# A change to a kernel

A Trainium2 kernel in Tile. Each change is traced through the code before it is run; then its result is given, and at the end why.

## The inputs

From the reference program:

~~~python
D_MODEL = 1024
BATCH = 1
SEQ = 2048
DEPTH = 2
N_EVEN = (DEPTH + 1) // 2
N_ODD = DEPTH // 2
DN_ALPHA = (2.0 * DEPTH) ** 0.25
DN_BETA = (8.0 * DEPTH) ** -0.25
RNN_WIDTH = D_MODEL // 2
RNN_HEADS = 8
RNN_HEAD_DIM = RNN_WIDTH // RNN_HEADS
CONV_WIDTH = 4
RG_C = 8.0
MLA_HEADS = 8
MLA_NOPE = 64
MLA_ROPE = 32
MLA_V = 64
MLA_Q_RANK = D_MODEL // 4
MLA_KV_RANK = D_MODEL // 8
MLA_WIDTH = MLA_HEADS * MLA_V
ROPE_THETA = 10000.0
Q_BLOCK = 128
AB_WIDTH = RNN_WIDTH + MLA_WIDTH
AB_IN = RNN_WIDTH + AB_WIDTH + MLA_Q_RANK + MLA_KV_RANK + MLA_ROPE
SSD_INNER = 2 * D_MODEL
SSD_HEAD_DIM = 64
SSD_HEADS = SSD_INNER // SSD_HEAD_DIM
SSD_GROUPS = 4
SSD_STATE = 128
SSD_CHUNK = 128
SSD_CONV_DIM = SSD_INNER + 2 * SSD_GROUPS * SSD_STATE
SSD_IN = SSD_INNER + SSD_CONV_DIM + SSD_HEADS
kernel_name = "hybrid_rglru_mla_ssd_deepnorm"
~~~

The reference program's inputs, by name, type and shape:

~~~text
x: float32 [1, 2048, 1024]
positions: int32 [1, 2048]
ab_w_in: float32 [1, 1024, 1952]
ab_conv_w: float32 [1, 4, 512]
ab_conv_b: float32 [1, 512]
ab_gate_a_w: float32 [1, 8, 64, 64]
ab_gate_a_b: float32 [1, 512]
ab_gate_x_w: float32 [1, 8, 64, 64]
ab_gate_x_b: float32 [1, 512]
ab_lambda: float32 [1, 512]
mla_q_norm: float32 [1, 256]
mla_kv_norm: float32 [1, 128]
mla_w_uq: float32 [1, 256, 768]
mla_w_ukv: float32 [1, 128, 1024]
ab_w_out: float32 [1, 1024, 1024]
ab_ln_g: float32 [1, 1024]
ab_ln_b: float32 [1, 1024]
ssd_w_in: float32 [1, 1024, 5152]
ssd_conv_w: float32 [1, 4, 3072]
ssd_conv_b: float32 [1, 3072]
ssd_dt_bias: float32 [1, 32]
ssd_a_log: float32 [1, 32]
ssd_d: float32 [1, 32]
ssd_norm: float32 [1, 2048]
ssd_w_out: float32 [1, 2048, 1024]
ssd_ln_g: float32 [1, 1024]
ssd_ln_b: float32 [1, 1024]
~~~

## The kernel

This version passes the check below. Parts that the changes do not touch are left out, as marked.

~~~python
import math
from contextlib import ExitStack
import concourse.bass as bass
import concourse.tile as tile
from concourse import mybir
F32 = mybir.dt.float32
F32R = mybir.dt.float32r
I32 = mybir.dt.int32
AF = mybir.ActivationFunctionType
ALU = mybir.AluOpType
AX = mybir.AxisListType
P = 128
SEQ = 2048
DM = 1024
CH = 512
NCH = SEQ // CH
KB = DM // P
NT = SEQ // P
ALPHA = (2.0 * 2) ** 0.25
NEG = -2.0 ** 100
SCALE = 96 ** -0.5
C_ID, C_TRI, C_ONE = 0, 128, 256
C_FREQ, C_PH, C_TURN = 384, 416, 448
# ... lines 24 to 30 stand in the diff
VB = 2
SP, F1, F2 = 4, 6, 3
VISITS = ([(t, (0,)) for t in range(F1 + F2)] + [(t, (1,)) for t in range(F1 + F2)]
          + [(t, (0, 1)) for t in range(F1 + F2, NT)])
XS = (2, 3, 6, 7, 8, 9, 4, 5, 0, 1)
class K:
    def __init__(self, tc, A, out, dbg=None):
        self.tc, self.nc, self.A, self.out, self.dbg = tc, tc.nc, A, out, dbg or {}
        self.defer = []
        self.unit = 0
    def later(self, lag, fn):
        self.defer.append((self.unit + lag, fn))
    def tick(self):
        self.unit += 1
        while True:
            due = [d for d in self.defer if d[0] <= self.unit]
            if not due:
                return
            d = due[0]
            self.defer.remove(d)
            d[1]()
    def flush(self):
        while self.defer:
            self.tick()
    def flush_of(self, *names):
        while True:
# ... lines 57 to 61 left out
    def load_at(self, at, slot, src, lag=3, eng=None, rows=None):
        nc, box = self.nc, []
        eng = eng or (nc.vector, nc.gpsimd)
        def read():
            st = self.stp.tile([P, 1024], F32, tag="st", name="st")
            nc.sync.dma_start(out=st, in_=src)
            box.append(st)
        def split():
            dst = self.W[:, slot] if isinstance(slot, int) else slot
            hi, lo = dst[:, 0:1024], dst[:, 1024:2048]
            if rows is not None:
                for k in range(2):
                    h, w = slice(512 * k, 512 * k + 512), rows[:, k:k + 1]
                    nc.scalar.activation(out=hi[:, h], in_=box[0][:, h], func=AF.Copy, scale=w)
                    nc.vector.scalar_tensor_tensor(out=lo[:, h], in0=box[0][:, h], scalar=w, in1=hi[:, h].bitcast(F32),
                                                   op0=ALU.mult, op1=ALU.subtract)
                return
            if eng[0] is nc.vector:
                nc.scalar.copy(hi, box[0])
            else:
                nc.gpsimd.tensor_scalar(out=hi, in0=box[0], scalar1=1.0, scalar2=0.0, op0=ALU.mult, op1=ALU.add)
            for k in range(2):
                h = slice(512 * k, 512 * k + 512)
                self.lo(eng[k], lo[:, h], box[0][:, h], hi[:, h])
        self.later(at + lag, split)
        if at:
            self.later(at, read)
# ... lines 89 to 91 left out
        return self.pp.tile([P, 512], F32, tag="ps", name="ps")
    def lo(self, eng, out, src, hi):
        eng.tensor_tensor(out=out, in0=src, in1=hi.bitcast(F32), op=ALU.subtract)
    def mm3(self, ps, terms):
        n = len(terms)
        for i, ((ah, al), (bh, bl)) in enumerate(terms):
            if i and i % 4 == 0:
                self.tick()
            self.nc.tensor.matmul(ps, ah, bh, start=(i == 0), stop=False)
            self.nc.tensor.matmul(ps, ah, bl, start=False, stop=False)
            self.nc.tensor.matmul(ps, al, bh, start=False, stop=(i == n - 1))
    def load_w(self, slot, src):
        nc = self.nc
        st = self.stp.tile([P, 1024], F32, tag="st", name="st")
        nc.sync.dma_start(out=st, in_=src)
        hi, lo = self.W[:, slot, 0:1024], self.W[:, slot, 1024:2048]
        nc.scalar.copy(hi, st)
        self.lo(nc.gpsimd, lo, st, hi)
    def ktile(self, idx):
        i = idx % self.nring
        t = self.ring[:, i, :] if i < 10 else self.W[:, (i - 10) // 2, (i % 2) * 1024:(i % 2) * 1024 + 1024]
        return t[:, 0:512], t[:, 512:1024]
    def run(self):
        nc, tc, A = self.nc, self.tc, self.A
        with ExitStack() as ctx:
            dp = ctx.enter_context(tc.tile_pool(name="dram", bufs=1, space=bass.MemoryType.DRAM))
            core = ctx.enter_context(tc.tile_pool(name="core", bufs=1))
            ctx.enter_context(tc.manual_schedule())
            self.W = core.tile([P, 10, 2048], F32R, name="W")
            self.core = core
            self.stp = ctx.enter_context(tc.tile_pool(name="stp", bufs=2))
# ... lines 123 to 129 left out
            D = self.D = {}
            D["y0"] = dp.tile([NT, P, KB, P], F32, name="d_y0")
            D["sg"] = dp.tile([4, P, SEQ], F32, name="d_sg")
            D["kr"] = dp.tile([NCH, P, 2, 512], F32R, name="d_kr")
            D["q"] = dp.tile([8, NCH, P, 512], F32, name="d_q")
            D["k"] = dp.tile([4, NCH, P, 2, 512], F32R, name="d_k")
            D["x1"] = dp.tile([SEQ, DM], F32, name="d_x1")
            D["x1T"] = dp.tile([NCH, P, KB, 2, 512], F32R, name="d_x1T")
            D["li"] = dp.tile([len(GROUPS), 512], F32, name="d_li")
            D["cs"] = dp.tile([NT, 32, P], F32, name="d_cs")
            D["tab"] = dp.tile([NCH, 4, P, 4, 5, 8], F32, name="d_tab")
            D["y1"] = dp.tile([NT, P, 16, P], F32, name="d_y1")
            self.pp = ctx.enter_context(tc.tile_pool(name="ps", bufs=8, space=bass.MemoryType.PSUM))
# ... lines 143 to 163 left out
    def xdma(self, c, kp):
        if kp in (0, 2) or self.xall:
            st = self.xsp.tile([P, 2, 512], F32, tag="xs", name="xs", bufs=1 + self.xall)
        else:
            st = self.stp.tile([P, 2, 512], F32, tag="st", name="st")
        self.nc.sync.dma_start(out=st, in_=self.A["xT"][c % NCH, :, 2 * kp:2 * kp + 2, :])
        return st
    def xsplit(self, c, kp, st):
        nc = self.nc
        for j in range(2):
            hi, lo = self.xk(c, 2 * kp + j)
            (nc.vector.tensor_copy if j and kp == 3 else nc.scalar.copy)(hi, st[:, j])
            self.lo(nc.vector if j else nc.gpsimd, lo, st[:, j], hi)
    def xk(self, c, kb):
        return self.ktile(self.xbase + c * KB + kb)
    def wblk(self, slot, kb):
        w = self.W[:, slot, :]
        return w[:, kb * 128:kb * 128 + 128], w[:, 1024 + kb * 128:1024 + kb * 128 + 128]
    def layer0(self):
        nc, tc, A = self.nc, self.tc, self.A
# ... lines 184 to 205 left out
        with ExitStack() as c2:
            self.at = c2.enter_context(tc.tile_pool(name="at", bufs=1))
            self.prp = lambda: c2.enter_context(tc.tile_pool(name="pr", bufs=2))
            self.phase_attn()
            self.flush()
    def chunk_units(self, c, units, more, done=0):
        nxt = {}
        for u, fn in enumerate(units):
# ... lines 214 to 219 left out
            fn()
# ... lines 221 to 223 left out
    def phase_a1(self):
        nc, A, p, v = self.nc, self.A, self.a1, self.nc.vector
        wab = p.tile([P, 4, 2, 2, 128], F32R, name="wab")
        gst = [p.tile([P, 2, 512], F32, tag="aa", name="aa", bufs=2)[:, 0] for _ in range(2)]
        for st in gst:
            nc.gpsimd.memset(st, 0.0)
        ws = self.stp.tile([P, 1024], F32, tag="st", name="st")
        xs = [p.tile([P, 2, 512], F32, tag=k, name=k, bufs=2) for k in ("xc", "r", "ig", "hh")]
        for kp in range(4):
            if kp < 2:
                nc.sync.dma_start(out=ws[:, 512 * kp:512 * kp + 512], in_=A["wA"][0][:, 512 * kp:512 * kp + 512])
            nc.sync.dma_start(out=xs[kp], in_=A["xT"][0, :, 2 * kp:2 * kp + 2, :])
        for kp in range(4):
            if kp < 2:
                hi, lo = (self.W[:, 2, 1024 * i + 512 * kp:1024 * i + 512 * kp + 512] for i in range(2))
                nc.scalar.copy(hi, ws[:, 512 * kp:512 * kp + 512])
                self.lo(v, lo, ws[:, 512 * kp:512 * kp + 512], hi)
            self.xsplit(0, kp, xs[kp])
        self.load_w(3, A["wA"][1])
# ... lines 243 to 264 left out
        def load_gates():
            for n, nm in enumerate(("rga", "rgx")):
                st = gst[n].rearrange("p (k n) -> p k n", k=4)
                nc.scalar.copy(wab[:, :, n, 0, :], st)
                self.lo(v, wab[:, :, n, 1, :], st, wab[:, :, n, 0, :])
        self.later(GT, load_gates)
        def mask():
            nc.scalar.copy(self.im[:, 0], self.ident)
            nc.scalar.copy(self.im[:, 1], ns)
# ... lines 274 to 278 left out
        def pair(c, q):
# ... lines 280 to 283 left out
            def conv(j, ps):
# ... lines 285 to 289 left out
                nc.scalar.activation(out=o, in_=ps, func=AF.Identity, scale=w(3), bias=v0[:, V_CB + b:V_CB + b + 1])
                for k in range(3):
                    d = 3 - k
                    for dst, src in ((o[:, d:], ps[:, :512 - d]), (o[:, :d], halo[:, b, k:])):
                        v.scalar_tensor_tensor(out=dst, in0=src, scalar=w(k), in1=dst, op0=ALU.mult, op1=ALU.add)
                v.tensor_copy(halo[:, b], ps[:, 509:512])
                def split():
                    hl = p.tile([P, 2, 512], F32R, tag="hl", name="hl", bufs=2)
                    nc.scalar.copy(hl[:, 0], o)
                    self.lo(v, hl[:, 1], o, hl[:, 0])
                    self.later(GL, lambda: gates(j, hl))
                self.later(2, split)
            def gates(j, hl):
                b = 2 * q + j
                for n, (k, vb) in enumerate((("r", V_BA), ("ig", V_BX))):
                    ps = self.psum()
                    self.mm3(ps, [((wab[:, b, n, 0], wab[:, b, n, 1]), (hl[:, 0], hl[:, 1]))])
# ... lines 307 to 312 left out
            def tail1():
                a, r, ig, xc = (T[k] for k in ("aa", "r", "ig", "xc"))
                for j in range(2):
                    b = 2 * q + j
                    nc.scalar.activation(out=a[:, j], in_=r[:, j], func=AF.Exp, scale=ca[:, b:b + 1])
                for j in range(2):
                    b = 2 * q + j
                    nc.scalar.activation(out=r[:, j], in_=r[:, j], func=AF.Tanh, scale=nca[:, b:b + 1])
                for j in range(2):
                    nc.gpsimd.tensor_tensor(out=ig[:, j], in0=ig[:, j], in1=xc[:, j], op=ALU.mult)
            def tail2():
# ... lines 324 to 326 left out
                for j in range(2):
                    v.scalar_tensor_tensor(out=r[:, j], in0=a[:, j], scalar=1.0, in1=r[:, j],
                                           op0=ALU.add, op1=ALU.mult)
                    nc.gpsimd.tensor_tensor(out=ig[:, j], in0=ig[:, j], in1=r[:, j], op=ALU.mult)
            def tail3():
                a, h, ig, sg = (T[k] for k in ("aa", "hh", "ig", "sg"))
                for j in range(2):
                    b = 2 * q + j
                    v.tensor_tensor_scan(out=h[:, j], data0=a[:, j], data1=ig[:, j],
                                         initial=carry[:, b:b + 1], op0=ALU.mult, op1=ALU.add)
# ... lines 337 to 343 left out
            def unit(j, gate):
                u = q * 4 + gate * 2 + j
                if c == 0 and u < 6:
                    nw = (0, 1, 4, 5, 2, 3, 6, 7)[u + 2]
                    self.load_at(0, 2 + nw, A["wA"][nw], 2)
                if c == NCH - 1 and u >= 4:
# ... lines 350 to 360 left out
        for c in range(NCH):
            self.chunk_units(c, pair(c, 0) + pair(c, 1), True)
    def load_wc(self, s, at=1):
        nc = self.nc
        box = []
        def read():
            st = self.stp.tile([P, 2, 416], F32, tag="st", name="st")
            nc.sync.dma_start(out=st, in_=self.A["wC"][:, 2 * s:2 * s + 2, :])
            box.append(st)
        def split():
            w = self.W[:, (4, 5, 8, 9)[s], 0:1664].rearrange("p (h k n) -> p h k n", h=2, k=2)
            nc.scalar.copy(w[:, 0], box[0])
            for k, eng in enumerate((nc.vector, nc.gpsimd)):
                self.lo(eng, w[:, 1, k], box[0][:, k], w[:, 0, k])
        self.later(at + 2, split)
        self.later(at, read)
    def wc(self, kb):
        w = self.W[:, (4, 5, 8, 9)[kb // 2], 0:1664].rearrange("p (h k n) -> p h k n", h=2, k=2)
        return w[:, 0, kb % 2], w[:, 1, kb % 2]
    def a2_gate(self, b, c):
        ps = self.psum()
        self.mm3(ps, [(self.wblk((2, 3, 6, 7)[b], kb), self.xk(c, kb)) for kb in range(KB)])
# ... lines 383 to 387 left out
    def a2_begin(self):
        self.xbase = NCH * KB
# ... lines 390 to 397 left out
        for b in range(4):
            self.a2_first.append(self.a2_gate(b, 0))
            self.tick()
    def phase_a2(self):
        nc, A, p, v0, v = self.nc, self.A, self.a2, self.v0, self.nc.vector
        for b in range(4):
            self.a2_gate_post(b, 0, self.a2_first[b])
        self.cT = [self.ctp.tile([P, 2, 3, 512], F32R, name=f"cT{c}") for c in range(NCH)]
        self.wkv = self.ctp.tile([P, 2, 1024], F32R, name="wkv")
        self.rope = self.ctp.tile([P, NT, 64], F32, name="rope")
        def table():
# ... lines 409 to 415 left out
            v.tensor_tensor(out=k, in0=k, in1=row(C_TURN), op=ALU.add)
            v.tensor_scalar(out=k, in0=k, scalar1=12582912.0, scalar2=None, op0=ALU.add)
            v.tensor_scalar(out=k, in0=k, scalar1=-12582912.0, scalar2=None, op0=ALU.add)
            for cw in (6.28125, 0.0019340515136718750, 1.2556659e-06):
                v.scalar_tensor_tensor(out=ang, in0=k, scalar=-cw, in1=ang, op0=ALU.mult, op1=ALU.add)
            v.tensor_tensor(out=ang, in0=ang, in1=row(C_PH), op=ALU.add)
            v.tensor_scalar(out=ang, in0=ang, scalar1=-3.1415925, scalar2=3.1415925, op0=ALU.max, op1=ALU.min)
            self.later(3, lambda: sines(ang))
        def sines(ang):
# ... lines 425 to 427 left out
            nc.gpsimd.tensor_scalar(out=rope[:, :, 16:32], in0=rope[:, :, 0:16], scalar1=1.0, scalar2=0.0, op0=ALU.mult, op1=ALU.add)
            nc.gpsimd.tensor_scalar(out=rope[:, :, 32:48], in0=rope[:, :, 48:64], scalar1=-1.0, scalar2=0.0, op0=ALU.mult, op1=ALU.add)
# ... lines 430 to 432 left out
        def ctile(c, t):
            ps = self.psum()
            terms = []
            for kb in range(KB):
                hi, lo = self.xk(c, kb)
                terms.append(((hi[:, t * 128:t * 128 + 128], lo[:, t * 128:t * 128 + 128]), self.wc(kb)))
            self.mm3(ps[:, 0:416], terms)
            def post():
# ... lines 441 to 444 left out
                nc.gpsimd.tensor_scalar(out=s[:, 2:3], in0=s[:, 0:1], scalar1=1.0 / 256, scalar2=1e-6, op0=ALU.mult, op1=ALU.add)
                nc.gpsimd.tensor_scalar(out=s[:, 3:4], in0=s[:, 1:2], scalar1=1.0 / 128, scalar2=1e-6, op0=ALU.mult, op1=ALU.add)
                nc.gpsimd.tensor_tensor(out=s[:, 0:2], in0=s[:, 2:4], in1=self.half[:, 0:1].to_broadcast([P, 2]), op=ALU.pow)
                def norm():
                    nc.scalar.activation(out=cn[:, 0:256], in_=ps[:, 0:256], func=AF.Copy, scale=s[:, 0:1])
                    nc.scalar.activation(out=cn[:, 256:384], in_=ps[:, 256:384], func=AF.Copy, scale=s[:, 1:2])
                    nc.scalar.copy(cn[:, 384:416], ps[:, 384:416])
                def turn():
# ... lines 453 to 457 left out
                    v.tensor_tensor(out=cn[:, 384:512].rearrange("p (a b) -> p a b", a=4),
                                    in0=kk[:, 0:1].to_broadcast([P, 4, 32]), in1=kk[:, 1:2].to_broadcast([P, 4, 32]), op=ALU.add)
                self.later(1, norm)
                self.later(3 if c else 5, turn)
                self.later(5 if c else 8, lambda: post2(cn))
            def post2(cn):
# ... lines 464 to 468 left out
                lo = self.cT[c][:, 1, :, t * 128:t * 128 + 128]
                nc.scalar.copy(hi, p3[:, 0:3])
                self.lo(v, lo, p3[:, 0:3], hi)
                kr = self.W[:, 4 + t % 2, 1664:1920].rearrange("p (s n) -> p s n", s=2)
                nc.scalar.copy(kr[:, 0], p3[:, 3])
                self.lo(v, kr[:, 1], p3[:, 3], kr[:, 0])
# ... lines 475 to 477 left out
        for c in range(NCH):
            gs = [lambda b=b: gate(b, c) for b in range(4)] if c else []
            cs = [lambda t=t: ctile(c, t) for t in range(4)]
            self.chunk_units(c, gs + cs if c else [lambda: None] + cs, c + 1 < NCH, 0 if c else DONE)
            if c == 1:
                self.load_scaled(self.wkv[:, 0], self.wkv[:, 1], A["wkv"], v0[:, V_KN:V_KN + 1], 4)
    def load_scaled(self, dst_hi, dst_lo, src, g, lag):
        nc = self.nc
        st = self.stp.tile([P, 1024], F32, tag="st", name="st")
        nc.sync.dma_start(out=st, in_=src)
        def split():
            nc.gpsimd.tensor_scalar(out=st, in0=st, scalar1=g, scalar2=0.0, op0=ALU.mult, op1=ALU.add)
            nc.scalar.copy(dst_hi, st)
            self.lo(nc.gpsimd, dst_lo, st, dst_hi)
        self.later(lag, split)
# ... lines 493 to 495 left out
    def qkv_begin(self):
        nc, A, v = self.nc, self.A, self.nc.vector
        vv = self.W[:, 0:8, :].rearrange("p (a b) (k n) -> p a b k n", b=2, n=128)
        cT = self.cT
        self.cnt = 0
        def vunit(tt):
# ... lines 502 to 506 left out
            def post():
                for b in range(2):
                    hi = vv[:, :, b, tt, 64 * b:64 * b + 64]
                    lo = vv[:, :, b, tt, 64 - 64 * b:128 - 64 * b]
                    nc.scalar.copy(hi, p4[:, :, b])
                    self.lo(v, lo, p4[:, :, b], hi)
            self.later(1, post)
        def kunit(pr, c):
            ps = self.psum()
            self.mm3(ps, [((self.wkv[:, 0, pr * 128:pr * 128 + 128], self.wkv[:, 1, pr * 128:pr * 128 + 128]),
                           (cT[c][:, 0, 2], cT[c][:, 1, 2]))])
            def post():
                hl = self.stage()
                nc.scalar.copy(hl[:, 0], ps)
                self.lo(v, hl[:, 1], ps, hl[:, 0])
                nc.sync.dma_start(out=self.D["k"][pr, c].bitcast(F32), in_=hl.bitcast(F32))
            self.later(1, post)
        for kb in range(2):
            self.load_scaled(self.W[:, 8 + kb, 0:1024], self.W[:, 8 + kb, 1024:2048], A["wq"][:, kb, :],
                             self.v0[:, V_QN + kb:V_QN + kb + 1], 12 + 4 * kb)
        for c in range(NCH):
# ... lines 528 to 534 left out
    def phase_qkv(self):
        nc, p = self.nc, self.a3
        cT, D = self.cT, self.D
        T = {}
        def factors(c):
# ... lines 540 to 543 left out
            for e in range(2):
                nc.scalar.activation(out=t[64 * e:64 * e + 64], in_=pt[0:64], func=AF.Copy, scale=SCALE)
        def qunit(h, c):
            ps = self.psum()
            w = lambda s, kb: self.W[:, 8 + kb, s * 1024 + h * 128:s * 1024 + h * 128 + 128]
            self.mm3(ps, [((w(0, kb), w(1, kb)), (cT[c][:, 0, kb], cT[c][:, 1, kb])) for kb in range(2)])
            def post():
# ... lines 551 to 553 left out
                nc.scalar.activation(out=qf[o], in_=ps[o], func=AF.Copy, scale=SCALE)
# ... lines 555 to 559 left out
        for n, (pr, c, e) in enumerate(GROUPS):
            if n < 8:
                self.attn_kv(n)
            qunit(2 * pr + e, c)
# ... lines 564 to 571 left out
    def load_k(self, pr, kc, e):
        r = slice(64 * e, 64 * e + 64)
        self.nc.sync.dma_start(out=self.ring[r, 4 * e + kc, :].bitcast(F32),
                               in_=self.D["k"][pr, kc, r].bitcast(F32).rearrange("p s n -> p (s n)"))
    def attn_kv(self, i):
        kc, e = divmod(i, 2)
        r = slice(64 - 64 * e, 128 - 64 * e)
        self.nc.sync.dma_start(out=self.ring[r, 4 * e + kc, :].bitcast(F32),
                               in_=self.D["kr"][kc, r].bitcast(F32).rearrange("p s n -> p (s n)"))
        self.load_k(0, kc, e)
    def load_q(self, n):
        pr, c, e = GROUPS[n]
        self.qst[n] = self.stp.tile([P, 512], F32, tag="st", name="st")
        self.nc.sync.dma_start(out=self.qst[n], in_=self.D["q"][2 * pr + e, c])
    def split_q(self, n):
        nc, st, t = self.nc, self.qst.pop(n), self.ring[:, 8 + n % 2, :]
        nc.gpsimd.tensor_scalar(out=t[:, 0:512], in0=st, scalar1=1.0, scalar2=0.0, op0=ALU.mult, op1=ALU.add)
        self.lo(nc.gpsimd, t[:, 512:1024], st, t[:, 0:512])
    def phase_attn(self):
        nc, A, p, v = self.nc, self.A, self.at, self.nc.vector
        vv = self.W[:, 0:8, :].rearrange("p h (k n) -> p h k n", n=128)
        ring, D = self.ring, self.D
        N = len(GROUPS)
        im = self.im
        ptx = p.tile([P, 2, 1024], F32R, name="ptx")
        g, li, y = (p.tile([P, 512], F32, name=k) for k in ("g", "li", "y"))
        half = lambda e: slice(64 * e, 64 * e + 64)
        mx = [p.tile([P, 12], F32, name=f"mx{i}") for i in range(6)]
        sms = [p.tile([P, 8], F32, name=f"ls{i}") for i in range(4)]
        prp = self.prp()
        prob, sums, accs = {}, {}, {}
        ready, flow = [], []
        def scores(n, i):
# ... lines 605 to 611 stand in the diff
            ls = sums[n]
            def bank(kc):
                nw = 512 if kc < c else 128 * (i + 1)
                ps = self.psum()
                k = ring[:, 4 * e + kc, :]
                nc.tensor.matmul(ps[:, 0:nw], qh, k[:, 0:nw], start=True, stop=False)
                nc.tensor.matmul(ps[:, 0:nw], qh, k[:, 512:512 + nw], start=False, stop=False)
                nc.tensor.matmul(ps[:, 0:nw], ql, k[:, 0:nw], start=False, stop=kc < c)
# ... lines 620 to 631 stand in the diff
                        trans()
                    prob[n] = prp.tile([P, 7424], F32, tag="pr", name="pr")
                ps, nw = banks[b]
# ... lines 635 to 641 stand in the diff
            def total():
                if c:
# ... lines 644 to 652 stand in the diff
            i0 = max(0, kb - 4 * c)
            ps = self.psum()
            for i in range(i0, 4):
                o = 512 * c * i + 64 * i * (i + 1) + kb * 128
                nc.tensor.transpose(ps[:, i * 128:i * 128 + 128], prob[n][:, o:o + 128], self.ident)
            self.cnt += 1
            k = self.cnt % 6
            hl = self.W[:, 8 + k // 2, k % 2 * 1024:k % 2 * 1024 + 1024] if k < 4 else ptx[:, k - 4]
            hl = hl.rearrange("p (s n) -> p s n", s=2)
            w = slice(128 * i0, 512)
            self.later(TL, lambda: nc.scalar.copy(hl[:, 0, w], ps[:, w]))
            self.later(TL + 1, lambda: self.lo(v, hl[:, 1, w], ps[:, w], hl[:, 0, w]))
            flow.append((n, kb, hl, w))
            if kb == 4 * c + 3:
                prob[n] = None
            if len(flow) > LAG:
                pv()
            self.tick()
        def pv():
            n, kb, hl, w = flow.pop(0)
            pr, c, e = GROUPS[n]
# ... lines 674 to 679 stand in the diff
            for s in range(2):
                nc.tensor.matmul(acc[:, w], vv[:, 2 * pr + e, kb], hl[:, s, w],
                                 start=(kb == 0 and s == 0), stop=(kb == nkb - 1 and s == 1))
            if kb == nkb - 1:
                r, o = half(e), half(1 - e)
                def copy():
                    nc.scalar.copy(y[r], acc[o])
                    nc.gpsimd.tensor_tensor(out=g[r], in0=g[r], in1=li[r], op=ALU.mult)
                def add():
                    v.tensor_tensor(out=y[r], in0=y[r], in1=acc[r], op=ALU.add)
# ... lines 690 to 700 stand in the diff
            for i, s in enumerate(su):
                s()
                self.tick()
                if i == 1 and n + 1 < N:
                    self.split_q(n + 1)
                if i == 2 and n + 2 < N:
                    self.load_q(n + 2)
# ... lines 708 to 735 stand in the diff
            else:
# ... lines 737 to 744 stand in the diff
            self.tick()
        for hf in range(2):
            self.out0_mm(ps[hf], 0, hf, 4, 8)
            self.tick()
    def out0_load(self, tt):
        self.nc.sync.dma_start(out=self.ring[:, 6 + tt % 4, :].bitcast(F32),
                               in_=self.D["y0"][tt].rearrange("p k n -> p (k n)"))
    def out0_split(self, tt):
        nc, r = self.nc, 2 * (tt % 3)
        src = self.ring[:, 6 + tt % 4, :].bitcast(F32)
        nc.scalar.copy(self.ring[:, r, :], src)
        for k, eng in enumerate((nc.vector, nc.gpsimd)):
            h = slice(512 * k, 512 * k + 512)
            self.lo(eng, self.ring[:, r + 1, h], src[:, h], self.ring[:, r, h])
    def out0_mm(self, ps, tt, half, k0, k1):
        r, n0 = 2 * (tt % 3), half * 512
        for kb in range(k0, k1):
            ah, al = (self.ring[:, r + s, kb * 128:kb * 128 + 128] for s in range(2))
            bh, bl = self.W[:, kb, n0:n0 + 512], self.W[:, kb, 1024 + n0:1536 + n0]
            self.nc.tensor.matmul(ps, ah, bh, start=(kb == 0), stop=False)
            self.nc.tensor.matmul(ps, ah, bl, start=False, stop=False)
            self.nc.tensor.matmul(ps, al, bh, start=False, stop=(kb == KB - 1))
    def phase_out0(self, p):
        nc, A, D = self.nc, self.A, self.D
        gb = p.tile([P, 2, DM], F32, name="gb", bufs=1)
        nc.sync.dma_start(out=gb, in_=A["ln0"].partition_broadcast(P))
        xs = {}
# ... lines 772 to 775 left out
        def unit(tt, half):
# ... lines 777 to 783 left out
            def post():
                x, s = xs[tt]
                self.residual(x, s, ps, half)
                if half:
                    self.later(1, lambda: scale(x, s))
            self.later(2, post)
            def scale(x, s):
                self.layernorm(x, s, gb)
                nc.sync.dma_start(out=D["x1"][tt * P:tt * P + P, :], in_=x)
                self.later(4, lambda: turn(x))
            def turn(x):
                c, t = divmod(tt, 4)
                st = []
                for hf in range(2):
# ... lines 798 to 804 left out
                    nc.scalar.copy(f, p3)
                    nc.scalar.copy(o[:, :, 0], p3)
                    self.lo(nc.gpsimd, o[:, :, 1], f, o[:, :, 0])
                    st.append(o)
# ... lines 809 to 812 left out
        for tt in range(NT):
            if tt + 1 < NT:
                load_x(tt + 1)
            if 0 < tt and tt + 1 < NT:
                self.later(1, lambda tt=tt: self.out0_split(tt + 1))
            if 0 < tt and tt + 3 < NT:
                self.later(2, lambda tt=tt: self.out0_load(tt + 3))
# ... lines 820 to 828 left out
    def dt_setup(self, p):
        nc, A = self.nc, self.A
        self.wdt = p.tile([P, KB, 64], F32R, name="wdt", bufs=1)
        st = self.stp.tile([P, KB, 32], F32, tag="st", name="st")
        nc.sync.dma_start(out=st, in_=A["wdt"])
        nc.scalar.copy(self.wdt[:, :, 0:32], st)
        self.lo(nc.vector, self.wdt[:, :, 32:64], st, self.wdt[:, :, 0:32])
# ... lines 836 to 838 left out
    def dt_tile(self, p, tt, xt):
        nc = self.nc
        c, t = divmod(tt, 4)
        ps = self.psum()
        for kb in range(KB):
# ... lines 844 to 849 left out
        def post():
            nc.scalar.copy(d, ps[0:64, 0:128])
            self.later(2, turn)
        def turn():
            pt = self.psum()
            nc.tensor.transpose(pt[:, 0:64], d, self.ident[0:64, 0:64])
            def add():
                o = dr[:, t]
                nc.vector.tensor_tensor(out=o, in0=pt[:, 0:32], in1=self.dtv[:, 0], op=ALU.add)
                nc.vector.tensor_tensor(out=o, in0=o, in1=pt[:, 32:64], op=ALU.add)
                if t == 3:
                    self.dt_chunk(p, c, dr)
            self.later(1, add)
        self.later(1, post)
    def dt_chunk(self, p, c, dr):
        nc, D = self.nc, self.D
# ... lines 866 to 887 left out
        def turn():
# ... lines 889 to 892 left out
            nc.scalar.copy(ct, pt[0:32])
# ... lines 894 to 898 left out
        self.later(6, turn)
    def wslot(self, s):
        return s if s < 4 else (8, 9, 4, 5, 6, 7)[s - 4]
    def ssd_weights(self):
        A = self.A
        for s, at in ((6, 1), (7, 1), (8, 4), (9, 5), (0, 7), (1, 8), (2, 10), (3, 11)):
            self.load_at(at, self.wslot(s), A["w1"][0, s])
    def xslot(self, n, kb):
        return self.ring[:, XS[(KB * n + kb) % 10], :]
    def load_xk(self, n, *kbs):
        for kb in kbs:
            self.nc.sync.dma_start(out=self.xslot(n, kb).bitcast(F32),
                                   in_=self.D["x1T"][n % NCH, :, kb].bitcast(F32).rearrange("p s n -> p (s n)"))
    def phase_ssd(self, ctx):
        self.nring = 10
        nc, A, pc, D, v = self.nc, self.A, self.l1c, self.D, self.nc.vector
# ... lines 915 to 920 left out
        N = 4 * NCH
        xslot, load_xk = self.xslot, self.load_xk
        zw = lambda kb, s: self.W[:, kb // 2, s * 1024 + (kb % 2) * 512:s * 1024 + (kb % 2) * 512 + 512]
        G, S = {}, {}
        def table(n):
            g, c = divmod(n, NCH)
            t = S[n]["tab"] = p.tile([P, 4, 5, 8], F32, tag="tab", name="tab", bufs=2)
            nc.sync.dma_start(out=t, in_=D["tab"][c, g])
        def conv(g, u, ps, o):
            b = blk(g, 6 + u if u < 4 else u)
            w = lambda k: vec[:, b, k:k + 1]
            nc.scalar.activation(out=o, in_=ps, func=AF.Identity, scale=w(3), bias=w(4))
            def taps():
                for k in range(3):
                    d = 3 - k
                    for dst, src in ((o[:, d:], ps[:, :512 - d]), (o[:, :d], halo[:, u, k:])):
                        v.scalar_tensor_tensor(out=dst, in0=src, scalar=w(k), in1=dst, op0=ALU.mult, op1=ALU.add)
# ... lines 938 to 948 left out
        def post(n, s, ps):
            g, c = divmod(n, NCH)
            st = S[n]
# ... lines 952 to 954 left out
            elif s >= 6:
# ... lines 956 to 961 left out
        def pair(n, ss, mid=None, free=None):
            us = [(s, self.psum(), list(terms(n, s))) for s in ss]
            def block(ps, tm, k):
                (ah, al), (bh, bl) = tm[k]
                nc.tensor.matmul(ps, ah, bh, start=(k == 0), stop=False)
                nc.tensor.matmul(ps, ah, bl, start=False, stop=False)
                nc.tensor.matmul(ps, al, bh, start=False, stop=(k == KB - 1))
# ... lines 969 to 993 left out
        def step(n, j, t0):
            g, c = divmod(n, NCH)
            tt = 4 * c + j
            first, last = tt == 0, tt == NT - 1
            tok = slice(j * 128, j * 128 + 128)
            R = {}
            def prep():
                if j == 0:
                    table(n)
                R["t"] = [S[n]["tab"][:, j, i] for i in range(5)]
                e = p.tile([P, 8, 128], F32, tag="e", name="e", bufs=2)
                nc.sync.dma_start(out=e, in_=D["cs"][tt, 8 * g:8 * g + 8].partition_broadcast(P))
                R["e"] = e
            def expo():
                dt, cs, ecs, dd, cd = R["t"]
                e = R["e"]
                for hd in range(8):
                    nc.scalar.activation(out=e[:, hd], in_=e[:, hd], func=AF.Relu, scale=-1.0, bias=cs[:, hd:hd + 1])
                nc.scalar.activation(out=e, in_=e, func=AF.Exp, scale=-1.0)
            def turn():
                st = S[n]
                px = R["px"] = self.psum()
                for u in range(4):
                    nc.tensor.transpose(px[:, u * 128:u * 128 + 128], st["x", u][:, tok], self.ident)
                pb = R["pb"] = self.psum()
                nc.tensor.transpose(pb[:, 0:128], st["B"][:, tok], self.ident)
                nc.tensor.matmul(pb[:, 128:256], st["B"][:, tok], st["C"][:, tok], start=True, stop=True)
            def spread():
                dt, cs, ecs, dd, cd = R["t"]
                px, pb = R["px"], R["pb"]
                xs = R["xs"] = p.tile([P, 512], F32, tag="xs", name="xs")
                if not last:
                    t1 = R["t1"] = p.tile([P, 512], F32, tag="t1", name="t1")
                    v.tensor_tensor(out=bc(t1), in0=bc(px), in1=hb(dd), op=ALU.mult)
                bh = R["bh"] = p.tile([P, 2, 128], F32R, tag="bh", name="bh")
                nc.scalar.copy(bh[:, 0], pb[:, 0:128])
                cbm = p.tile([P, 128], F32, tag="cbm", name="cbm")
                v.tensor_tensor(out=cbm, in0=pb[:, 128:256], in1=cst[:, C_TRI:C_TRI + 128], op=ALU.mult)
                self.lo(v, bh[:, 1], pb[:, 0:128], bh[:, 0])
                xf = R["xf"] = p.tile([P, 512], F32, tag="xf", name="xf")
                v.tensor_tensor(out=bc(xf), in0=bc(px), in1=hb(dt), op=ALU.mult)
                v.tensor_tensor(out=R["e"], in0=R["e"],
                                in1=cbm.rearrange("p (o n) -> p o n", o=1).to_broadcast([P, 8, 128]), op=ALU.mult)
                if not first:
                    ch = R["ch"] = p.tile([P, 2, 128], F32R, tag="ch", name="ch")
                    nc.scalar.copy(ch[:, 0], S[n]["C"][:, tok])
                    self.lo(nc.gpsimd, ch[:, 1], S[n]["C"][:, tok], ch[:, 0])
                v.tensor_tensor(out=bc(xs), in0=bc(px), in1=hb(dsk[:, 8 * g:8 * g + 8]), op=ALU.mult)
            def split():
                if not last:
                    xd = R["xd"] = p.tile([P, 2, 512], F32R, tag="xd", name="xd")
                    nc.scalar.copy(xd[:, 0], R["t1"])
                    self.lo(v, xd[:, 1], R["t1"], xd[:, 0])
# ... lines 1047 to 1053 stand in the diff
                    for r in (slice(0, 64), slice(64, 128)):
                        nc.tensor.matmul(py[r, o], e[:, r], xf[:, o], start=True, stop=True)
                if not first:
# ... lines 1057 to 1070 stand in the diff
                else:
# ... lines 1072 to 1082 stand in the diff
                j2 = R["e"][:, 0:4].rearrange("p k n -> p (k n)")
                nc.scalar.activation(out=j2, in_=y, func=AF.Square, accum_out=q[:, 0:1])
                nc.gpsimd.tensor_scalar(out=q[:, 1:2], in0=q[:, 0:1], scalar1=1.0 / 512, scalar2=1e-6, op0=ALU.mult, op1=ALU.add)
                nc.gpsimd.tensor_tensor(out=q[:, 2:3], in0=q[:, 1:2], in1=self.half[:, 0:1], op=ALU.pow)
            def scale():
                nc.scalar.activation(out=R["y"], in_=R["y"], func=AF.Copy, scale=R["q"][:, 2:3])
            def back():
                y = R["y"]
                pt = R["pt"] = self.psum()
# ... lines 1092 to 1102 stand in the diff
            self.flush_of("phase_out0", "dt_")
            self.o0.close()
            p = ctx.enter_context(self.tc.tile_pool(name="l1", bufs=1))
            dsk = p.tile([P, 32], F32, name="dsk")
            nc.sync.dma_start(out=dsk, in_=A["dsk"].partition_broadcast(P))
            h = p.tile([P, 512], F32, name="h")
        def unit_order(n):
            if n == 0:
                return [4, 5, 6, 7, 8, 9, 0, 1, 2, 3]
            if n == N - 1:
                return [0, 1, 6, 7, 2, 8, 3, 4, 9, 5]
            return [4, 5, 6, 7, 8, 0, 1, 2, 3, 9] if n % NCH == 0 else [4, 5, 0, 6, 1, 7, 2, 8, 3, 9]
        for n in range(N):
            g, c = divmod(n, NCH)
            S[n] = {}
            if n:
                for j in range(4):
                    step(n - 1, j, 5 + 5 * j)
            if c == NCH - 1 and g + 1 < 4:
                for s, at in ((4, 1), (5, 2), (6, 6), (7, 10), (8, 14), (0, 16), (1, 19), (2, 21), (3, 24), (9, 26)):
                    self.load_at(at, self.wslot(s), A["w1"][g + 1, s])
            if n == N - 1:
                self.out1_weights()
            if c == 0:
                self.later(4, lambda: v.memset(halo, 0.0))
            order = unit_order(n)
            for i in range(0, 10, 2):
                more, mid, free = n + 1 < N, None, None
# ... lines 1131 to 1140 left out
        for j in range(4):
            step(N - 1, j, 5 + SP * j)
        self.out1_first()
    def out1_weights(self):
        self.o1w = {}
        self.nw = self.core.tile([P, 16], F32, name="nw")
        self.nc.sync.dma_start(out=self.nw, in_=self.A["nw"])
        for k, (sl, at) in enumerate(((4, 5), (5, 8), (6, 9), (0, 12), (1, 13), (2, 15), (3, 16), (8, 18), (9, 19), (7, 21))):
            self.o1w[k] = self.W[:, sl]
            self.load_at(at, sl, self.A["wo1"][k], rows=self.nw[:, 2 * (k % 8):2 * (k % 8) + 2])
# ... lines 1151 to 1156 left out
    def out1_split(self, i):
        nc = self.nc
        for q in range(2):
            src, (hi, lo) = self.ring[:, q].bitcast(F32), self.out1_slots(i, q)
            nc.scalar.copy(hi, src)
            self.lo(nc.gpsimd if q else nc.vector, lo, src, hi)
    def out1_mm(self, i, half):
        ps = self.psum()
# ... lines 1165 to 1167 left out
        for kb in range(16):
# ... lines 1169 to 1172 left out
            bh, bl = w[:, m0:m0 + 512], w[:, 1024 + m0:1536 + m0]
            self.nc.tensor.matmul(ps, ah, bh, start=(kb == 0), stop=False)
            self.nc.tensor.matmul(ps, ah, bl, start=False, stop=False)
            self.nc.tensor.matmul(ps, al, bh, start=False, stop=(kb == 15))
# ... lines 1177 to 1179 left out
    def out1_left(self, i, pool, tag, bufs):
        nc, tt = self.nc, VISITS[i][0]
# ... lines 1182 to 1184 left out
        ps = self.out1_mm(i, 0)
        def post():
            nc.vector.scalar_tensor_tensor(out=x, in0=x, scalar=ALPHA, in1=ps, op0=ALU.mult, op1=ALU.add)
            nc.sync.dma_start(out=rows, in_=x)
        self.later(2, post)
    def out1_first(self):
        for i in range(F1):
            self.out1_left(i, self.stp, "st", 2)
    def phase_out1(self):
        nc, A, D = self.nc, self.A, self.D
        with ExitStack() as c1:
# ... lines 1196 to 1202 left out
            for k in range(6):
                self.o1w[10 + k] = w2[:, k]
                self.load_at((0, 0, 3, 4, 6, 7)[k], w2[:, k], A["wo1"][10 + k], rows=self.nw[:, 4 + 2 * k:6 + 2 * k])
            gb = p.tile([P, 2, DM], F32, name="gb1", bufs=1)
            nc.sync.dma_start(out=gb, in_=A["ln1"].partition_broadcast(P))
            def post(tt, half, ps, only):
# ... lines 1209 to 1212 left out
                if half:
                    self.later(1, lambda: scale(tt, x, s))
            def scale(tt, x, s):
# ... lines 1216 to 1233 left out
    def residual(self, x, s, ps, half):
# ... lines 1235 to 1237 left out
        nc.vector.scalar_tensor_tensor(out=xh, in0=xh, scalar=ALPHA, in1=ps, op0=ALU.mult, op1=ALU.add)
        self.statistics(x, s, half)
    def statistics(self, x, s, half):
        nc = self.nc
        nc.vector.bn_stats(out=s[:, 6 * half:6 * half + 6], in_=x[:, half * 512:half * 512 + 512])
        if half:
            nc.vector.bn_aggr(out=s[:, 12:14], in_=s[:, 0:12])
            nc.gpsimd.tensor_scalar(out=s[:, 14:15], in0=s[:, 13:14], scalar1=1.0, scalar2=1e-5, op0=ALU.mult, op1=ALU.add)
            nc.gpsimd.tensor_tensor(out=s[:, 15:16], in0=s[:, 14:15], in1=self.half[:, 0:1], op=ALU.pow)
    def layernorm(self, x, s, gb, h=slice(0, DM), eng=None):
# ... lines 1248 to 1250 left out
        if eng:
            eng.tensor_tensor(out=x, in0=x, in1=gb[:, 1, h], op=ALU.add)
            return
        for k, eng in enumerate((nc.vector, nc.gpsimd)):
            h = slice(512 * k, 512 * k + 512)
            eng.tensor_tensor(out=x[:, h], in0=x[:, h], in1=gb[:, 1, h], op=ALU.add)
    def softplus(self, z, src):
# ... lines 1258 to 1262 left out
        nc.vector.tensor_scalar(out=t, in0=e, scalar1=2.0, scalar2=None, op0=ALU.add)
# ... lines 1264 to 1266 left out
        nc.vector.tensor_scalar(out=t, in0=q, scalar1=2.0 / 17, scalar2=2.0 / 15, op0=ALU.mult, op1=ALU.add)
        for n in (13, 11, 9, 7, 5, 3, 1):
            nc.vector.tensor_tensor(out=t, in0=t, in1=q, op=ALU.mult)
            nc.vector.tensor_scalar(out=t, in0=t, scalar1=2.0 / n, scalar2=None, op0=ALU.add)
        nc.vector.tensor_tensor(out=t, in0=t, in1=e, op=ALU.mult)
        nc.vector.scalar_tensor_tensor(out=o, in0=src, scalar=0.0, in1=t, op0=ALU.max, op1=ALU.add)
# ... lines 1273 to 1286 left out
def arrange(inp):
# ... lines 1288 to 1292 left out
    o["xT"] = c(g["x"][0].T.reshape(KB, P, NCH, CH).transpose(2, 1, 0, 3))
# ... lines 1294 to 1310 left out
    o["wo0"] = c(g["ab_w_out"][0].reshape(KB, P, DM))
# ... lines 1312 to 1322 left out
    o["nw"] = c(g["ssd_norm"][0].reshape(16, P).T)
# ... lines 1324 to 1343 left out
~~~

## The check

Each version is built for the chip and then run in the instruction-level simulator with its race detector on. The run must end, and the outputs must be finite and agree with the reference within bounds. A version can fail by a data race, a semaphore race, a deadlock, NaN or inf, wrong values, a read of memory that it has not written, or a refusal by the build. The simulator fills memory that was never written with NaN and refuses most reads of bytes that still belong to an earlier tile. Tile gives a tile its slot at its first write; tiles of one tag take their slots in the order in which the code first writes them, while other ready work may be reordered; a deadlock over slots is found when the kernel is built. The race detector takes semaphore waits and drains, with what follows from them, as order. Queue order serves between TensorE's matmuls and transposes, except in the row-tile case below; on another engine it does not order a compute instruction's write after an earlier compute instruction's read, whatever the distance. It also counts as data races, when nothing orders them, two engines on one PSUM bank and 32-partition quadrant, reads included; two matmuls from different row tiles of one tiling mode into one bank and quadrant; and two Pool instructions in which different Q7 cores both read or both write the same 16 partitions, the cores being counted from each operand's start partition. A wait on an engine's compute instruction covers its earlier compute instructions. Most reads of SBUF or PSUM bytes last written under another tensor's name are refused, padding included.

## Change 1, to the kernel above

~~~diff
--- before.py
+++ after.py
@@ -24,7 +24,7 @@
 NCST = 480
 V_CW, V_CB, V_BA, V_BX, V_LAM, V_QN, V_KN = 0, 16, 20, 24, 28, 32, 34
 NV0 = 35
-GROUPS = [(pr, c, e) for pr in range(4) for c in ((0, 1, 2, 3) if pr % 2 else (3, 2, 1, 0)) for e in range(2)]
+GROUPS = [(pr, c, e) for pr in range(4) for c in ((3, 1, 0, 2) if pr == 3 else (3, 2, 1, 0)) for e in range(2)]
 EL, TL, LAG, SLACK = 3, 1, 5, 4
 GL, GT, RT = 3, 3, 5
 DONE, AT, ST, LA = 3, 1, 2, 2
@@ -605,7 +605,7 @@
             pr, c, e = GROUPS[n]
             q = ring[:, 8 + n % 2, :]
             qh, ql = q[:, i * 128:i * 128 + 128], q[:, 512 + i * 128:512 + i * 128 + 128]
-            m, banks = mx[(4 * n + i) % 6], []
+            m, banks = mx[(4 * n + i) % 6], {}
             nm = m[:, 4:5] if c else m[:, 0:1]
             if i == 0:
                 sums[n] = sms[n % 4]
@@ -620,12 +620,12 @@
                 if kc == c:
                     nc.tensor.matmul(ps[:, nw - 128:nw], im[:, 0], im[:, 1], start=False, stop=True)
                 v.tensor_reduce(out=m[:, kc:kc + 1], in_=ps[:, 0:nw], axis=AX.X, op=ALU.max, negate=True)
-                banks.append((ps, nw))
-                if kc == c:
+                banks[kc] = ps, nw
+                if kc == 0:
                     if c:
                         v.tensor_reduce(out=nm, in_=m[:, 0:c + 1], axis=AX.X, op=ALU.min)
                     for b in range(c + 1):
-                        self.later(b + EL, lambda b=b: expo(b))
+                        self.later(b + EL, lambda b=b: expo(c - b))
             def expo(b):
                 if n not in prob:
                     while ready and ready[0][0] < n - 1:
@@ -635,7 +635,7 @@
                 o = 512 * c * i + 64 * i * (i + 1) + 512 * b
                 acc = m[:, 6 + b:7 + b] if c else ls[:, i:i + 1]
                 nc.scalar.activation(out=prob[n][:, o:o + nw], in_=ps[:, 0:nw], func=AF.Exp, bias=nm, accum_out=acc)
-                if b == c:
+                if b == 0:
                     if i == 3:
                         ready.extend((n, kb) for kb in range(4 * c + 4))
                     self.later(1, total)
@@ -644,9 +644,9 @@
                     v.tensor_reduce(out=ls[:, i:i + 1], in_=m[:, 6:7 + c], axis=AX.X, op=ALU.add)
                 if i == 3:
                     v.reciprocal(out=ls[:, 4:8], in_=ls[:, 0:4])
-                    nc.sync.dma_start(out=D["li"][n].rearrange("(i p) -> p i", p=P), in_=ls[:, 4:8])
                     sums.pop(n)
-            return [lambda kc=kc: bank(kc) for kc in range(c + 1)]
+                    self.later(1, lambda: nc.sync.dma_start(out=D["li"][n].rearrange("(i p) -> p i", p=P), in_=ls[:, 4:8]))
+            return [lambda kc=kc: bank(kc) for kc in range(c, -1, -1)]
         def trans():
             n, kb = ready.pop(0)
             pr, c, e = GROUPS[n]
@@ -674,6 +674,7 @@
             nkb = 4 * c + 4
             if kb == 0:
                 accs[n] = self.psum()
+            if kb == nkb - 2:
                 nc.sync.dma_start(out=li[half(e)], in_=D["li"][n].partition_broadcast(64))
                 nc.sync.dma_start(out=g[half(e)], in_=D["sg"][pr, half(e), c * 512:c * 512 + 512])
             acc = accs[n]
@@ -690,11 +691,13 @@
                     accs.pop(n)
                 def fin():
                     nc.gpsimd.tensor_tensor(out=y[r], in0=y[r], in1=g[r], op=ALU.mult)
+                def store():
                     nc.sync.dma_start(out=D["y0"][4 * c:4 * c + 4, r, 4 + pr, :].rearrange("t p n -> p t n"),
                                       in_=y[r].rearrange("p (t n) -> p t n", n=P))
                 self.later(1, copy)
                 self.later(2, add)
                 self.later(3, fin)
+                self.later(5, store)
         for n in range(N):
             pr, c, e = GROUPS[n]
             su = [b for i in range(4) for b in scores(n, i)]
@@ -708,28 +711,26 @@
                 for _ in range(-(-len(ready) // (len(su) - i + SLACK))):
                     trans()
             if pr < 3:
-                if pr % 2 == 0:
-                    self.load_k(pr + 1, c, e)
-                elif c == 3:
-                    for kc in range(NCH):
-                        self.load_k(pr + 1, kc, e)
-            k = n - (N - 8)
+                self.load_k(pr + 1, c, e)
+            k = n - (N - 9)
             if 0 <= k < 6:
                 self.load_at(0, k, A["wo0"][k], 7, (nc.gpsimd, nc.gpsimd))
-        k, old = 0, True
+        k, old, ws = 0, True, []
+        def last_w(i):
+            nc.scalar.copy(self.W[:, 6 + i, 0:1024], ws[i])
+            self.lo(v, self.W[:, 6 + i, 1024:2048], ws[i], self.W[:, 6 + i, 0:1024])
+        def read_w():
+            for i in range(2):
+                ws.append(self.stp.tile([P, 1024], F32, tag="st", name="st"))
+                nc.sync.dma_start(out=ws[i], in_=A["wo0"][6 + i])
+        todo = [(0, read_w), (1, lambda: [self.out0_load(tt) for tt in range(4)]),
+                (6, lambda: self.out0_split(0)), (8, lambda: self.out0_split(1))]
         while ready or flow or any(d[1].__qualname__.endswith("expo") for d in self.defer):
-            if k == 2:
-                for tt in range(4):
-                    self.out0_load(tt)
+            while todo and todo[0][0] <= k:
+                todo.pop(0)[1]()
             if old and k > 3 and not any(x[0] < N - 1 for x in ready + flow):
                 old = False
-                self.load_w(6, A["wo0"][6])
-            if k == 8:
-                self.out0_split(0)
-                st = self.stp.tile([P, 1024], F32, tag="st", name="st")
-                nc.sync.dma_start(out=st, in_=A["wo0"][7])
-            if k == 10:
-                self.out0_split(1)
+                self.later(2, lambda: last_w(0))
             k += 1
             if ready:
                 trans()
@@ -737,8 +738,11 @@
                 if flow:
                     pv()
                 self.tick()
-        nc.scalar.copy(self.W[:, 7, 0:1024], st)
-        self.lo(v, self.W[:, 7, 1024:2048], st, self.W[:, 7, 0:1024])
+        for _, fn in todo:
+            fn()
+        if old:
+            last_w(0)
+        last_w(1)
         ps = self.out0_ps = [self.psum(), self.psum()]
         for hf in range(2):
             self.out0_mm(ps[hf], 0, hf, 0, 4)
@@ -1047,7 +1051,7 @@
                     if not first:
                         nc.gpsimd.tensor_tensor(out=bc(h), in0=bc(h), in1=hb(R["t"][4]), op=ALU.mult)
             def products():
-                bh, ch, xd, xf, hl = (R.get(k) for k in ("bh", "ch", "xd", "xf", "hl"))
+                ch, xf = R.get("ch"), R["xf"]
                 py = R["py"] = self.psum()
                 for k in range(8):
                     o, e = slice(k * 64, k * 64 + 64), R["e"][:, k]
@@ -1057,14 +1061,12 @@
                     hl = G["hl"]
                     po = R["po"] = self.psum()
                     self.mm3(po, [((ch[:, 0], ch[:, 1]), (hl[:, 0], hl[:, 1]))])
+            def products2():
+                bh, xd = R["bh"], R.get("xd")
                 if not last:
                     pst = R["pst"] = self.psum()
                     self.mm3(pst, [((bh[:, 0], bh[:, 1]), (xd[:, 0], xd[:, 1]))])
-            def state():
-                if first:
-                    v.tensor_copy(h, R["pst"])
-                elif not last:
-                    v.tensor_tensor(out=h, in0=h, in1=R["pst"], op=ALU.add)
+            def out():
                 y = R["y"] = p.tile([P, 512], F32, tag="y", name="y", bufs=2)
                 if first:
                     v.tensor_tensor(out=y, in0=R["xs"], in1=R["py"], op=ALU.add)
@@ -1072,11 +1074,16 @@
                     v.tensor_tensor(out=bc(y), in0=bc(R["po"]), in1=hb(R["t"][2]), op=ALU.mult)
                     v.tensor_tensor(out=y, in0=y, in1=R["py"], op=ALU.add)
                     nc.gpsimd.tensor_tensor(out=y, in0=y, in1=R["xs"], op=ALU.add)
+                nc.gpsimd.tensor_tensor(out=y, in0=y, in1=S[n]["z", j], op=ALU.mult)
+            def state():
+                if first:
+                    v.tensor_copy(h, R["pst"])
+                elif not last:
+                    v.tensor_tensor(out=h, in0=h, in1=R["pst"], op=ALU.add)
                 if not last:
                     hl = G["hl"] = p.tile([P, 2, 512], F32R, tag="hl", name="hl")
                     nc.scalar.copy(hl[:, 0], h)
                     self.lo(v, hl[:, 1], h, hl[:, 0])
-                nc.gpsimd.tensor_tensor(out=y, in0=y, in1=S[n]["z", j], op=ALU.mult)
             def norm():
                 y = R["y"]
                 q = R["q"] = p.tile([P, 4], F32, tag="q", name="q", bufs=2)
@@ -1092,11 +1099,13 @@
                 for u in range(4):
                     nc.tensor.transpose(pt[:, u * 128:u * 128 + 128], y[:, u * 128:u * 128 + 128], self.ident)
             def store():
-                o = p.tile([P, 512], F32, tag="yo", name="yo", bufs=2)
+                o = R["o"] = p.tile([P, 512], F32, tag="yo", name="yo", bufs=2)
                 nc.scalar.copy(o, R["pt"])
+            def write():
+                o = R["o"]
                 nc.sync.dma_start(out=D["y1"][tt, :, 4 * g:4 * g + 4].rearrange("p k n -> p (k n)"), in_=o)
-            for at, fn in ((-4, prep), (-1, expo), (0, turn), (0, spread), (2, split), (4, products), (4, state),
-                           (6, norm), (8, scale), (10, back), (10, store)):
+            for at, fn in ((-4, prep), (-1, expo), (0, turn), (0, spread), (2, split), (4, products), (4, out), (5, products2), (5, state),
+                           (6, norm), (8, scale), (10, back), (10, store), (12, write)):
                 self.later(t0 + at, fn)
         def open_l1():
             nonlocal p, h, dsk
~~~

### Trace

1. The hunks, in order.
 - GROUPS: pr 0 to 2 run c = 3,2,1,0; pr 3 runs 3,1,0,2. This touches the order of q, K, V and `prob`.
 - scores: `banks` becomes a dict, banks run kc = c..0, and expo runs c..0. This touches PSUM tag "ps" and the `mx` tiles.
 - total: the `li` DMA moves one unit later.
 - pv: the `li` and `g` loads move to kb == nkb-2, and `store` goes to lag 5.
 - Group loop: `load_k(pr + 1, c, e)` runs always; the wo0 loads start at n = 23.
 - Tail: a `todo` list, two "st" tiles in `ws`, and `last_w`.
 - SSD: products is split, out/state are separated, and the write moves to lag 12.

2. K ring. Group (pr,c,e) reads slots 4e+0..4e+c. With c falling, slot 4e+c has no later reader in that pr, so `load_k(pr + 1, c, e)` after the group is in place. For pr 3, nothing overwrites K before c=2 runs. `self.ring[r, 4 * e + kc, :]` keeps all four chunks. Closed.

3. Score arithmetic. For c=3 the banks run 3,2,1,0. `if kc == 0` runs the min over m[:,0:4] after all four reduces. expo(3) comes at +3 and expo(0) at +6, where `b == 0` fires total. Within one row tile, widths and offsets in `prob` depend on b alone. For c=0, nm is m[:,0:1], written by the one bank. With six mx tiles, the nearest reuse after a c=1 group is 6 single-bank steps away, and total comes at +5. Closed.

4. `li`: total is at +1 and its DMA at +2 after ready is extended. The read comes in pv of kb = nkb-2, which for nkb = 4 follows three transposes and the lag of 5, each transpose with a tick. It is written first.

5. "st" tiles, bufs=2. At the end of n=27 wo0[4] is read, and its split is due 7 ticks on. n=28 (c=0) has 4 score ticks plus its trans ticks, with 8 entries of n=27 arriving during it. Roughly ten ticks pass before wo0[5] wants a slot. The tail's two tiles come after the split of q31. No cycle is seen.

6. `prob`. expo holds `if n not in prob:`, then `while ready and ready[0][0] < n - 1: trans()`, then `prob[n] = prp.tile(...)`. trans ends in `self.tick()`, which advances `unit` and runs due entries. Question: can a second expo of the same n run inside this loop? It can if the loop has an entry to flush and c ≥ 1, since expo(c) and expo(c-1) are due one unit apart. The leftovers therefore have to be counted at the new jump, n=25 (c=3) to n=26 (c=1).

7. n=24 to n=25. n=24 has 16 score steps, enough to drain the 4 entries of n=23, so ready is empty at its end. Let its last bank be at unit u; expo(0) is due at u+6. In n=25, the score ticks i=0..4 reach u+2..u+6, so at i=4 ready gets 16 entries. Trans count at i=4: ceil(16/(16-4+4)) = 1. At i=5 it is 15/15 = 1, and so on down to i=15, 5/5 = 1. Twelve are done, and (24,12)..(24,15) remain.

8. n=25 to n=26. Let n=25's last bank be at u'. Its expo(0) is due at u'+6. The score tick gives u'+1 and the trans u'+2. n=26 has `su` of length 8.
 - i=0: bank 1 of row tile 0 at u'+2, tick u'+3. ceil(4/12) = 1 trans, tick u'+4, three left.
 - i=1: bank 0 at u'+4. It registers expo(1) for u'+7 and expo(0) for u'+8. Tick u'+5. ceil(3/11) = 1 trans, two left, tick u'+6. n=25's expo(0) fires here and appends 16 entries.
 - i=2: bank at u'+6, tick u'+7. expo(1) of n=26 fires. The head of ready is (24,14), and 24 < 25 holds.

9. Inside that expo(1): trans pops (24,14) and its tick moves to u'+8. expo(0) of n=26 is due and runs nested. 26 is still not in `prob`, the head (24,15) is < 25, so one more trans runs (tick u'+9). Then `prob[26]` becomes tile A, and the activation writes A columns 0:512. On return, the outer loop sees head 25 and stops. With no second test it executes `prob[n] = prp.tile(...)` again: tile B. expo(1) writes B columns 512:640. Later expos of n=26 find 26 in `prob` and write B at o of 640 upward.

10. Effect. For i=0, c=1, trans reads `prob[n][:, o:o + 128]` with o = kb*128; for kb=0..3 that is B columns 0:512. Under B those bytes are written by nobody. A has no accessor after its activation, so B can take a slot without a cycle (n=25 holds the other). The transpose then reads bytes last written under A or an older "pr" tile; most reads of bytes last written under another tensor's name are refused.

11. Does the same nesting arise in the unchanged part, n=1 (c=3) to n=2 (c=2)? Four are left at the start. i=0 and i=1 take one each, leaving two, with unit u'+6. The first full row tile ends at i=2, bank at u'+6, so expo is due at u'+9. At i=2, tick u'+7, ceil(18/14) = 2 trans pop both, the second before its tick reaches u'+9. The flush has nothing to do there. The two-bank group directly after c=3 brings expo forward and opens the gap. It is new in pr 3, where the old order was 0,1,2,3.

12. Tail. n=29's last pv falls around i=8 of n=31, and its store five ticks later, before `out0_load` at k=1. `last_w(0)` at +2 fires at the latest in the two ticks between the out0_mm halves, before W[:,6] is read. Lines 564 to 571, which use GROUPS in phase_qkv, are left out and carry no weight here.

13. SSD. `out` reads py and po, written by `products` at the same lag. `state` follows `products2` at 5. G["hl"] of the previous step is used by products before state rewrites it, five units apart. `write` reads R["o"] set by `store`. The y tile (bufs=2) is read last by back at 10. Nothing is found.

14. Weighing: the double allocation of `prob[26]` follows from fixed counts in Python, not from engine timing, so it occurs in every build. The forecast is that the build completes and that the simulator stops at the transposes of group 26, on B's never-written columns 0:512. Wrong values or NaN would come only if that read were allowed.

Verdict before the run: it reads memory that it has not written, or goes out of bounds (chance of passing: 6 in 100).

### Result

The version passed the check. It also gave the right result on a Trainium2 chip.

## Why change 1 passed

A near version deadlocked:

~~~text
DeadlockException: Deadlock detected!
Tile xs_21997 (needed by I-22011, InstTensorTensor from kernel.py::1046) is waiting for a slot of tag 'xs' (without tag= or offset=, a tile's tag is its name) of pool 'l1' (bufs=1); all of that tag's slots are held by xs_21874.
Tile e_22012 (needed by I-22013, InstDMACopy from kernel.py::1010) is waiting for a slot of tag 'e' (without tag= or offset=, a tile's tag is its name) of pool 'l1' (bufs=2); all of that tag's slots are held by e_21735, e_21889.
If the tiles on a line above must be live at the same time, raise bufs= for their tag or give some of them another tag.
  line 1349, in kernel: with _tile.TileContext(nc) as tc:
~~~

From that version to this one (the hunks that bear on the fault; 4 others are left out):

~~~diff
--- before.py
+++ after.py
@@ -1068,9 +1067,5 @@
                     pst = R["pst"] = self.psum()
                     self.mm3(pst, [((bh[:, 0], bh[:, 1]), (xd[:, 0], xd[:, 1]))])
-            def state():
-                if first:
-                    v.tensor_copy(h, R["pst"])
-                elif not last:
-                    v.tensor_tensor(out=h, in0=h, in1=R["pst"], op=ALU.add)
+            def out():
                 y = R["y"] = p.tile([P, 512], F32, tag="y", name="y", bufs=2)
                 if first:
@@ -1080,9 +1075,14 @@
                     v.tensor_tensor(out=y, in0=y, in1=R["py"], op=ALU.add)
                     nc.gpsimd.tensor_tensor(out=y, in0=y, in1=R["xs"], op=ALU.add)
+                nc.gpsimd.tensor_tensor(out=y, in0=y, in1=S[n]["z", j], op=ALU.mult)
+            def state():
+                if first:
+                    v.tensor_copy(h, R["pst"])
+                elif not last:
+                    v.tensor_tensor(out=h, in0=h, in1=R["pst"], op=ALU.add)
                 if not last:
                     hl = G["hl"] = p.tile([P, 2, 512], F32R, tag="hl", name="hl")
                     nc.scalar.copy(hl[:, 0], h)
                     self.lo(v, hl[:, 1], h, hl[:, 0])
-                nc.gpsimd.tensor_tensor(out=y, in0=y, in1=S[n]["z", j], op=ALU.mult)
             def norm():
                 y = R["y"]
@@ -1105,5 +1105,5 @@
                 o = R["o"]
                 nc.sync.dma_start(out=D["y1"][tt, :, 4 * g:4 * g + 4].rearrange("p k n -> p (k n)"), in_=o)
-            for at, fn in ((-4, prep), (-1, expo), (0, turn), (0, spread), (2, split), (4, products), (5, products2), (5, state),
+            for at, fn in ((-4, prep), (-1, expo), (0, turn), (0, spread), (2, split), (4, products), (4, out), (5, products2), (5, state),
                            (6, norm), (8, scale), (10, back), (10, store), (12, write)):
                 self.later(t0 + at, fn)
~~~

The place that could most easily break is tag `xs` of pool `l1`, with bufs=1. The last four steps are queued at `5 + SP * j`, with SP = 4. Step j+1's `spread`, which writes the new `xs` on Vector, therefore falls at lag 4 of step j.

In the near version the readers of step j's `xs` sat in `state` at lag 5. The new `xs` write then stood in Vector's order ahead of step j's Vector ops on `y`. It waited for the Pool add `in1=R["xs"]` to free the slot, and that add waited for those Vector ops: a cycle. The message names this tag, with xs_21997 waiting on xs_21874. The `e` line is likely downstream: `norm` uses `R["e"]` and needs `y`. With step spacing 5, lag 5 only ties with the next `spread`.

Now `(4, out)` ties with that `spread`. `due[0]` takes entries in list order, and step j was queued first, so `out` is issued first.

`bh` (bufs=1) still overlaps: its new write at lag 4 precedes `products2` at lag 5. That TensorE read needs `bh` and `xd` of step j, not the blocked write. The deciding rules are in the code and the message.

The trace in hindsight. Steps 9 to 11 carried the forecast. The double `prob[n] = prp.tile(...)` does follow from the printed counts, but step 11, "It is new in pr 3", stopped one group early. Carried on to n=3, one entry of n=1 is left when its first expo falls due. That expo's flush ticks into the second one, and 3 is allocated twice. Bank order does not alter this timing, so the passing kernel has it too.

Step 10 assumed B's columns 0:512 were unwritten. With bufs=2 and n=25 holding one slot, B likely takes A's slot, where those values lie. Why the name check stayed silent is not shown.

Step 13 never visited `xs` at SP = 4. Its "five units apart" is also wrong: `products` (lag 4) reads `hl` one unit before `state` (lag 5) rewrites it.

To carry over. When a deferred reader of a bufs=1 tile changes its lag, compare that lag with the smallest step spacing, and check whether the next write is queued ahead of work on its own engine that frees the slot. Before blaming a new order for a fault, run the same count through the groups that the passing kernel already has.
